# A change to a kernel

A Trainium2 kernel in Tile. Each change is traced through the code before it is run; then its result is given, and at the end why.

## The inputs

From the reference program:

~~~python
D_MODEL = 2048
BATCH = 1
SEQ = 256
DEPTH = 1
ATTN_HEADS = 8
ATTN_HEAD_DIM = 128
ATTN_WIDTH = ATTN_HEADS * ATTN_HEAD_DIM
MOBA_BLOCK = 256
MOBA_TOPK = 3
MOBA_Q_CHUNK = 32
RWKV_HEAD_DIM = 64
RWKV_WIDTH = D_MODEL - ATTN_WIDTH
RWKV_HEADS = RWKV_WIDTH // RWKV_HEAD_DIM
DECAY_LORA = 96
AAA_LORA = 96
GATE_LORA = 256
RWKV_GN_EPS = RWKV_HEAD_DIM * 1e-5
PEER_HEADS = 8
PEER_NKEYS = 128
PEER_EXPERTS = PEER_NKEYS * PEER_NKEYS
PEER_DKEY = 256
PEER_HALF = PEER_DKEY // 2
PEER_TOPK = 16
PEER_TOK_CHUNK = 128
RMS_EPS = 1e-6
NEG = -1e30
RWKV_COLS = 3 * RWKV_WIDTH + DECAY_LORA + AAA_LORA + GATE_LORA
IN_COLS = 3 * ATTN_WIDTH + RWKV_COLS
kernel_name = "hymba_moba_rwkv7_peer_block"
_drawn_inputs = setup_inputs
def setup_inputs(seed: int = 0) -> dict:
    key = jax.random.key(seed)
    ks = jax.random.split(key, 22)
    f32 = jnp.float32
    nrm = lambda kk, shape, sc: jax.random.normal(kk, shape, f32) * sc
    L = DEPTH
    return {
        'x': nrm(ks[0], (BATCH, SEQ, D_MODEL), 1.0),
        'norm1_g': 1.0 + nrm(ks[1], (L, D_MODEL), 0.02),
        'w_in': nrm(ks[2], (L, D_MODEL, IN_COLS), D_MODEL ** -0.5),
        'rwkv_mu': jax.random.uniform(ks[3], (L, RWKV_COLS), f32),
        'rwkv_w0': jnp.tile(jnp.linspace(-6.0, -1.0, RWKV_HEAD_DIM, dtype=f32), RWKV_HEADS)[None]
                   + nrm(ks[4], (L, RWKV_WIDTH), 0.1),
        'rwkv_w2': nrm(ks[5], (L, DECAY_LORA, RWKV_WIDTH), 0.1 * DECAY_LORA ** -0.5),
        'rwkv_a0': nrm(ks[6], (L, RWKV_WIDTH), 0.5),
        'rwkv_a2': nrm(ks[7], (L, AAA_LORA, RWKV_WIDTH), AAA_LORA ** -0.5),
        'rwkv_g2': nrm(ks[8], (L, GATE_LORA, RWKV_WIDTH), GATE_LORA ** -0.5),
        'rwkv_k_k': 0.85 + nrm(ks[9], (L, RWKV_WIDTH), 0.02),
        'rwkv_k_a': 1.0 + nrm(ks[10], (L, RWKV_WIDTH), 0.02),
        'rwkv_r_k': nrm(ks[11], (L, RWKV_HEADS, RWKV_HEAD_DIM), 0.1),
        'rwkv_ln_g': 1.0 + nrm(ks[12], (L, RWKV_WIDTH), 0.02),
        'rwkv_ln_b': nrm(ks[13], (L, RWKV_WIDTH), 0.02),
        'w_out': nrm(ks[14], (L, ATTN_WIDTH + RWKV_WIDTH, D_MODEL), D_MODEL ** -0.5),
        'norm2_g': 1.0 + nrm(ks[15], (L, D_MODEL), 0.02),
        'peer_wq': nrm(ks[16], (L, D_MODEL, PEER_HEADS * PEER_DKEY), D_MODEL ** -0.5),
        'peer_sub_keys': nrm(ks[17], (L, PEER_HEADS, 2, PEER_NKEYS, PEER_HALF), PEER_HALF ** -0.5),
        'peer_u': nrm(ks[18], (L, PEER_EXPERTS, D_MODEL), D_MODEL ** -0.5),
        'peer_v': nrm(ks[19], (L, PEER_EXPERTS, D_MODEL), PEER_HEADS ** -0.5),
        'final_g': 1.0 + nrm(ks[20], (D_MODEL,), 0.02),
    }
def setup_inputs(seed=0):
    import zlib
    import numpy as np
    out = dict(_drawn_inputs(seed))
    spreads = {}
    factors = {'rwkv_w2': 7.986,
     'rwkv_k_k': 43.116,
     'rwkv_k_a': 3.342,
     'rwkv_ln_g': 9.62,
     'rwkv_ln_b': 17.092,
     'final_g': 23.649,
     'norm2_g': 10.425}
    for name, (base, spread) in spreads.items():
        noise = np.random.default_rng([zlib.crc32(name.encode()), seed]).standard_normal(out[name].shape)
        drawn = base * np.exp(spread * noise) if base else spread * noise
        out[name] = __import__('jax').numpy.asarray(drawn.astype(out[name].dtype))
    for name, factor in factors.items():
        out[name] = (out[name] * factor).astype(out[name].dtype)
    return out
~~~

## The kernel

This version passes the check below. Parts that the changes do not touch are left out, as marked.

~~~python
import math
from contextlib import ExitStack
import numpy as np
import concourse.bass as bass
import concourse.tile as tile
from concourse import mybir
from concourse._compat import with_exitstack
F32 = mybir.dt.float32
F32R = mybir.dt.float32r
BF16 = mybir.dt.bfloat16
I32 = mybir.dt.int32
U32 = mybir.dt.uint32
AF = mybir.ActivationFunctionType
ALU = mybir.AluOpType
AX = mybir.AxisListType
PSUM = bass.MemoryType.PSUM
DRAM = bass.MemoryType.DRAM
P = 128
S = 256
D = 2048
KT = D // P
HK = KT // 2
AH = 8
RJ = 8
CH = 64
NC = S // CH
LOR = 96
EPS = 1e-6
GN_EPS = 64 * 1e-5
CDEC = math.exp(-0.5)
NKEY = 128
TOPK = 16
NEXP = NKEY * NKEY
BIG = -1e30
C_N1, C_N2, C_NF = 0, 16, 32
C_MR, C_MK, C_MV, C_MW, C_MA, C_MG = 48, 56, 64, 72, 73, 74
C_W0, C_A0, C_KK, C_KA, C_RK, C_LG, C_LB = 76, 84, 92, 100, 108, 116, 124
NCOL = 132
K_ID, K_BO, K_ONE = 0, 128, 256
K_MSK = 384
K_LV = K_MSK + 320
K_M1T = K_LV + 6 * 128
K_HM = K_M1T + 128
K_RS = K_HM + 128
K_AL = K_RS + NC * (CH + 1)
K_IO = K_AL + 512
K_E = K_IO + 128
K_SU = K_E + 128
NK = K_SU + 128
C0, C1, MID, DN = 28, 28, 51, 2
B1, BM = C0 * 128, (C0 + C1) * 128
BT = BM + (NKEY - DN + 1) * 128
ROW = 257
def consts():
# ... lines 55 to 80 left out
    c[:, K_IO:K_IO + P] = np.arange(P)[None]
    c[:, K_E:K_E + P] = p[:, None] * NKEY + np.arange(P)[None]
    c[:, K_SU:K_SU + P] = p[:, None] < p[None]
    return c
def col128(a):
    return np.asarray(a).reshape(-1, P).T
def blocks(w, width):
    n = w.shape[1] // width
    return np.ascontiguousarray(w.reshape(2, HK, P, n, width).transpose(3, 0, 2, 1, 4))
def pack(x, norm1_g, w_in, rwkv_mu, rwkv_w0, rwkv_w2, rwkv_a0, rwkv_a2, rwkv_g2,
         rwkv_k_k, rwkv_k_a, rwkv_r_k, rwkv_ln_g, rwkv_ln_b, w_out, norm2_g,
         peer_wq, peer_sub_keys, peer_u, peer_v, final_g):
    A = lambda a: np.asarray(a)
# ... lines 94 to 107 left out
    u = A(peer_u)[0]
    return {
        "x": np.ascontiguousarray(A(x)[0].reshape(S, KT, P).transpose(2, 1, 0)),
        "cols": cols,
# ... lines 112 to 122 left out
        "wq": blocks(A(peer_wq)[0], P),
        "sk": np.ascontiguousarray(A(peer_sub_keys)[0].transpose(3, 0, 1, 2).reshape(P, 16, NKEY)),
        "u": np.ascontiguousarray(u.reshape(NKEY, NKEY, 2, HK, P).transpose(1, 2, 4, 3, 0)),
        "v": np.ascontiguousarray(A(peer_v)[0].reshape(NKEY, NKEY, D)),
    }
_INS = ["x", "cols", "consts", "w_lora", "w_gate", "w_rkv", "w_qkv", "w2", "a2", "g2",
        "x_rows", "final_g", "w_out", "wq", "sk", "u", "v"]
@with_exitstack
def block_kernel(ctx: ExitStack, tc: tile.TileContext, x, cols, consts, w_lora, w_gate, w_rkv, w_qkv,
                 w2, a2, g2, x_rows, final_g, w_out, wq, sk, u, v, out, dbg=None, stage=9):
    nc = tc.nc
    dbg = dbg or {}
    T = S
    BW = 8 * S
    SYNC = mybir.DependencyInfo(mybir.DependencyClass.Sync, mybir.DependencyReason.DATA)
    cp = ctx.enter_context(tc.tile_pool(name="cp", bufs=1))
    dp = ctx.enter_context(tc.tile_pool(name="dp", bufs=1, space=DRAM))
    raws = ctx.enter_context(tc.tile_pool(name="raws", bufs=3))
    spl = ctx.enter_context(tc.tile_pool(name="spl", bufs=2))
    mp = ctx.enter_context(tc.tile_pool(name="mp", bufs=1))
    gate_d = dp.tile([P, KT, BW], F32, name="gate_d")
    rows_d = dp.tile([BT, ROW], F32, name="rows_d")
    h_d = dp.tile([S, D], F32, name="h_d")
    def cc(base, j=0):
        return cs[:, base + j:base + j + 1]
    halves = []
    for i in range(2):
        halves += [(w_lora[m, i].rearrange("p k c -> p (k c)"), HK * LOR) for m in range(2)]
    ORDER = [("r", 0), ("r", 1)] + [x for j in range(2, RJ) for x in (("r", j), ("a", j - 2))] + [("a", AH - 2), ("a", AH - 1)]
    blocks_ = [(w_gate, m) for m in range(2)]
    for what, n in ORDER:
        blocks_ += [((w_rkv if what == "r" else w_qkv), 3 * n + i) for i in range(3)]
    halves += [(w[m, i].rearrange("p k c -> p (k c)"), HK * P) for w, m in blocks_ for i in range(2)]
    KP = (4, 5, 6, 7, 0, 1, 2, 3)
    halves += [(w_out[m, i].rearrange("p k c -> p (k c)"), 1024) for m in range(4) for i in KP]
    if stage >= 3:
        halves += [(wq[m, i].rearrange("p k c -> p (k c)"), HK * P) for m in range(KT) for i in range(2)]
        halves += [(u[m, i].rearrange("p k c -> p (k c)"), HK * P) for m in range(NKEY) for i in range(2)]
        halves += [(v[:, m, i * 1024:(i + 1) * 1024], HK * P) for m in range(NKEY - DN, NKEY) for i in range(2)]
    state = {"next": 0, "ready": [], "pools": [spl]}
    def prefetch():
        if state["next"] >= len(halves):
            return
        src, n = halves[state["next"]]
        state["next"] += 1
        raw = raws.tile([P, HK * P], F32, tag="raw", name="raw")
        nc.sync.dma_start(raw[:, :n], src)
        pool = state["pools"][state["next"] % len(state["pools"])]
        if isinstance(pool, tuple):
            hi, lo = pool
        else:
            hi = pool.tile([P, HK * P], F32R, tag="whi", name="whi")
            lo = pool.tile([P, HK * P], F32R, tag="wlo", name="wlo")
        nc.scalar.activation(hi[:, :n], raw[:, :n], AF.Copy)
        state["dve"] = nc.vector.tensor_tensor(lo[:, :n], raw[:, :n], hi[:, :n].bitcast(F32), op=ALU.subtract)
        state["ready"].append((hi, lo))
    def half():
        while len(state["ready"]) < 2 and state["next"] < len(halves):
            prefetch()
        return state["ready"].pop(0)
    def gemm_half(ps, width, xh, xl, kts, first, last):
        hi, lo = half()
        for k, kt in enumerate(kts):
            a, b = hi[:, k * width:(k + 1) * width], lo[:, k * width:(k + 1) * width]
            nc.tensor.matmul(ps, a, xh(kt), start=first and k == 0, stop=False)
            nc.tensor.matmul(ps, a, xl(kt), start=False, stop=False)
            state["mm"] = nc.tensor.matmul(ps, b, xh(kt), start=False, stop=last and k == HK - 1)
            if k % 4 == 3:
                yield
    def together(pss, width, xh, xl):
        for i in range(2):
            for ps in pss:
                yield from gemm_half(ps, width, xh, xl, range(i * HK, (i + 1) * HK), i == 0, i == 1)
    def gemm(ps, width, xh, xl):
        for i in range(2):
            yield from gemm_half(ps, width, xh, xl, range(i * HK, (i + 1) * HK), i == 0, i == 1)
    def gemm_wide(ps, xk):
        for i in range(2):
            hi, lo = half()
            for k in range(HK):
                x_ = xk(i * HK + k)
                nc.tensor.matmul(ps.rearrange("p z t -> p (z t)"), hi[:, k * P:(k + 1) * P],
                                 x_.rearrange("p z t -> p (z t)"), start=i + k == 0, stop=False, skip_group_check=True)
                state["mm"] = nc.tensor.matmul(ps[:, 0, :], lo[:, k * P:(k + 1) * P], x_[:, 0, :], start=False,
                                               stop=i == 1 and k == HK - 1, skip_group_check=True)
                if k % 4 == 3:
                    yield
    def split(hi, lo, src):
        nc.scalar.activation(hi, src, AF.Copy)
        nc.vector.tensor_tensor(lo, src, hi.bitcast(F32), op=ALU.subtract)
    def split_scaled(hi, lo, src, col):
        nc.scalar.activation(hi, src, AF.Copy, scale=col)
        nc.vector.scalar_tensor_tensor(lo, src, col, hi.bitcast(F32), op0=ALU.mult, op1=ALU.subtract)
    TW = NC * (CH + 1)
    XB = 2
    RING = {"x": 4, "e": 12, "n": 6, "r": 3, "k": 3, "v": 3, "y": 2, "b": 2}
    def tmp(name, ring="e"):
        return w1.tile([P, TW], F32, tag="t" + ring, bufs=RING[ring], name=name)
    eps_t = cp.tile([P, 1], F32, name="eps_t")
    nc.vector.memset(eps_t, EPS)
    warm1 = cp.tile([P, 1], F32, name="warm1")
    nc.scalar.activation(warm1, eps_t, AF.Sqrt)
    cs = cp.tile([P, NCOL], F32, name="cs")
    nc.sync.dma_start(cs, cols)
    xT = mp.tile([P, KT, S], F32, tag="mh", name="xT")
    ml = mp.tile([P, KT, S], F32R, tag="ml", name="ml")
# ... lines 229 to 234 left out
    kb = cp.tile([P, 384], F32, name="kb")
    ident, bones, ones = kb[:, 0:128], kb[:, 128:256], kb[:, 256:384]
    xps = ExitStack()
    xp = xps.enter_context(tc.tile_pool(name="xp", bufs=1))
    ph1 = ExitStack()
    p1 = ph1.enter_context(tc.tile_pool(name="p1", bufs=1))
    w1 = ph1.enter_context(tc.tile_pool(name="w1", bufs=1))
    pps = ExitStack()
    pp = pps.enter_context(tc.tile_pool(name="pp", bufs=1, space=PSUM))
    BANKS = {"gm": 2, "mm": 1, "pw": 1, "px": 1, "pc": 1, "ch": 2}
    def bank(tag, shape=None):
        return pp.tile(shape or [P, S], F32, tag=tag, bufs=BANKS[tag], name="ps_" + tag)
    xh = xp.tile([P, KT, S], F32R, tag="xh", name="xh")
    xl = xp.tile([P, KT, S], F32R, tag="xl", name="xl")
    xhk, xlk = (lambda kt: xh[:, kt, :]), (lambda kt: xl[:, kt, :])
    rstd1 = p1.tile([P, S], F32, name="rstd1")
    for kt in range(KT):
        split_scaled(xh[:, kt, :], xl[:, kt, :], xT[:, kt, :], cc(C_N1, kt))
    def spread(dst, sums, make):
        ps = bank("mm")
        for t in range(2):
            r_ = make([P, 2])
            nc.vector.tensor_reduce(r_[:, 0:1], sums[t], axis=AX.X, op=ALU.add)
            nc.scalar.activation(r_[:, 0:1], r_[:, 0:1], AF.Sqrt, scale=1.0 / D, bias=eps_t)
            nc.vector.reciprocal(r_[:, 1:2], r_[:, 0:1])
            dg = make([P, P])
            nc.vector.tensor_scalar(dg, ident, r_[:, 1:2], None, op0=ALU.mult)
            yield
            nc.tensor.matmul(ps[:, t * P:(t + 1) * P], ones, dg, start=(t == 0), stop=(t == 1), skip_group_check=True)
        nc.scalar.activation(dst, ps, AF.Copy)
# ... lines 265 to 269 left out
    def first_norm():
        ps = bank("mm")
        with tc.issue_after(state["mm"].ins):
            nc.tensor.matmul(ps, ones, rstd1, start=True, stop=True)
        sd1 = tmp("sd1", "x")[:, :S]
        nc.scalar.activation(sd1, ps, AF.Sqrt, scale=1.0 / D, bias=eps_t)
        nc.vector.reciprocal(rstd1, sd1)
    mh = mp.tile([P, KT, S], F32R, tag="mh", name="mh")
    kr = p1.tile([P, NK - 384], F32, name="kr")
    def kc(base, n):
        return kr[:, base - 384:base - 384 + n]
    bo64 = p1.tile([P, P], F32, name="bo64")
    gneps = p1.tile([P, 1], F32, name="gneps")
    nc.vector.memset(gneps, GN_EPS)
    lor = p1.tile([P, 4, S], F32, name="lor")
    zt = p1.tile([P, ROW], F32, name="zt")
    nc.gpsimd.memset(zt, 0.0)
    wms = [p1.tile([P, NC, CH], F32, name=f"wm{i}") for i in range(1, 6)]
    for w in wms:
        nc.gpsimd.memset(w, 0.0)
    W = lambda name, shape, bufs=1: w1.tile(shape, F32, tag=name, bufs=bufs, name=name)
    def c4(t):
        return t.rearrange("p (c t) -> p c t", c=NC)
# ... lines 293 to 298 left out
    def bd(dst, src):
        nc.gpsimd.tensor_tensor(dst.rearrange("p c (h t) -> p c h t", h=2),
                                src.unsqueeze(2).to_broadcast([P, NC, 2, CH]), hm4, op=ALU.mult)
    def mixed(ps, width, mucol, dst):
        ext = tmp("ext", "x")[:, :S + 1]
        nc.gpsimd.memset(ext[:width, 0:1], 0.0)
        nc.vector.tensor_tensor(ext[:width, 1:], ps[:width], rstd1[:width], op=ALU.mult)
        df = tmp("df", "x")[:, :S]
        nc.gpsimd.tensor_tensor(df[:width], ext[:width, :S], ext[:width, 1:], op=ALU.subtract)
        nc.vector.scalar_tensor_tensor(dst, df[:width], mucol[:width], ext[:width, 1:], op0=ALU.mult, op1=ALU.add)
    def rwkv(j, r, k, vv):
# ... lines 310 to 388 left out
        M = W("M", [P, NC, 320], 2)
# ... lines 390 to 398 left out
        XT = W("XT", [P, NC, CH], 2)
# ... lines 400 to 411 left out
        for i in range(1, 6):
# ... lines 413 to 418 left out
            X = W("X", [P, NC, CH], XB)
# ... lines 420 to 434 left out
        XB_ = W("XB", [P, NC, 128], 2)
        bd(XB_, XT)
        y = tmp("y", "y")[:, :S]
        Z = None
        for c in range(NC):
# ... lines 440 to 458 left out
            if c < NC - 1:
# ... lines 460 to 470 left out
                Z = Zn
# ... lines 472 to 505 left out
    def attn(h, qkv):
# ... lines 507 to 511 left out
        R = W("M", [P, NC, 320], 2).rearrange("p a b -> p (a b)")
# ... lines 513 to 556 left out
    def clear(n):
        for _ in range(n):
            i = len(zero)
            if i < BM // P // 8:
                zero.append(nc.sync.dma_start(gv[:, 8 * i:8 * i + 8, :], zt.unsqueeze(1).to_broadcast([P, 8, ROW])))
    def products():
        pss = [bank(b, [P, S]) for b in ("pw", "px")]
        for n, _ in enumerate(together([ps[:LOR] for ps in pss], LOR, xhk, xlk)):
# ... lines 565 to 571 left out
        for n, _ in enumerate(gemm(psg[1], P, xhk, xlk)):
# ... lines 573 to 580 left out
        def pair(j):
            got = []
            for i, mu in enumerate((C_MR, C_MK, C_MV)):
                ps = bank("gm")
                yield from gemm(ps, P, xhk, xlk)
                dst = tmp("rkv"[i], "rkv"[i])[:, :S]
                mixed(ps, P, cc(mu, j), dst)
                if j == 0 and i == 0:
                    nc.scalar.activation(lor[:, 2:4, :], lor[:, 2:4, :], AF.Sigmoid)
                    nc.scalar.activation(lor[:LOR, 0, :], lor[:LOR, 0, :], AF.Tanh)
                got.append(dst)
            live.append(rwkv(j, *got))
        def head(h):
            got = []
            for i in range(3):
                ps = bank("gm")
                yield from gemm(ps, P, xhk, xlk)
                dst = tmp("qkv"[i] + "a", "rkv"[i])[:, :S]
                nc.vector.tensor_tensor(dst, ps, rstd1, op=ALU.mult)
                got.append(dst)
            live.append(attn(h, got))
            clear(1)
        for k, (what, n) in enumerate(ORDER):
            while len(live) > 4:
                step_all()
            if what == "a":
                state["pools"] = [spl]
            yield from (pair if what == "r" else head)(n)
    def step_all(most=4):
        for g in list(live[:most]):
            if next(g, 0) == 0:
                live.remove(g)
    def deal(main):
        for _ in main:
            step_all()
    deal(products())
    def output():
        for m in range(4):
            pss = [bank("gm" if m % 2 == 0 else ("pw", "px")[t], [P, 512]) for t in range(2)]
            for n, kp in enumerate(KP):
                if m == 0 and n == 4:
                    yield "attention"
                hi, lo = half()
                for q in range(2):
                    kt = 2 * kp + q
                    for t in range(2):
                        ts_ = slice(t * P, (t + 1) * P)
                        first, last = n == 0 and q == 0, n == 7 and q == 1
                        wh, wl = hi[:, q * 512:(q + 1) * 512], lo[:, q * 512:(q + 1) * 512]
                        nc.tensor.matmul(pss[t], mh[:, kt, ts_], wh, start=first, stop=False)
# ... lines 631 to 633 left out
            yield m, pss
    while any(g.__name__ == "rwkv" for g in live):
        step_all()
    outs = output()
    for got in outs:
        if got == "attention":
            break
        step_all()
    while live:
        step_all()
    ph1.close()
    xps.close()
    if stage < 2:
        pps.close()
        return
    ap_ = ctx.enter_context(tc.tile_pool(name="ap", bufs=16))
    spl3 = ctx.enter_context(tc.tile_pool(name="spl3", bufs=1))
    state["pools"] = [spl, spl, spl3]
    sps = ExitStack()
    sp = sps.enter_context(tc.tile_pool(name="sp", bufs=1))
    def big(name, dt=F32, shape=None):
        t = ap_.tile([P, BW], dt, tag="A", name=name)
        if shape is None:
            return t
        n = shape[0] * shape[1]
        return t[:, :n].rearrange("p (a b) -> p a b", a=shape[0])
    def chunked(name, n, width, dt=F32):
        per = BW // width
        tiles = [big(f"{name}{i}", dt, (min(per, n - i * per), width)) for i in range(-(-n // per))]
        return lambda k: tiles[k // per][:, k % per, :]
    def small(name, dt=F32):
        return sp.tile([P, S], dt, tag="s", bufs=4, name=name)
    ht = [big(f"h{t}") for t in range(2)]
    for t in range(2):
        nc.sync.dma_start(ht[t], x_rows[t * P:(t + 1) * P, :])
    hg = chunked("hg", KT, S)
    yhk, ylk = chunked("yh", KT, S, F32R), chunked("yl", KT, S, F32R)
    jk = big("jk")
    ssq = sp.tile([P, 2, 4], F32, name="ssq")
    def turned(m):
        for kk in range(4 * m, 4 * m + 4):
            ps = bank("mm")
            for t in range(2):
                nc.tensor.transpose(ps[:, t * P:(t + 1) * P], ht[t][:, kk * P:(kk + 1) * P], ident)
            nc.scalar.activation(hg(kk), ps, AF.Copy, scale=cc(C_N2, kk))
            split(yhk(kk), ylk(kk), hg(kk))
            yield
    for got in outs:
# ... lines 682 to 686 left out
        for t in range(2):
            nc.vector.tensor_tensor(ht[t][:, cs_], ht[t][:, cs_], pss[t], op=ALU.add)
            nc.scalar.activation(jk[:, t * 512:(t + 1) * 512], ht[t][:, cs_], AF.Square, accum_out=ssq[:, t, m:m + 1])
            nc.gpsimd.dma_start(h_d[t * P:(t + 1) * P, cs_], ht[t][:, cs_])
        live.append(turned(m))
    while live:
        step_all()
    if "h" in dbg:
        for t in range(2):
            nc.sync.dma_start(dbg["h"][t], ht[t])
    if stage < 3:
        sps.close()
        pps.close()
        return
    rstd2 = sp.tile([P, S], F32, name="rstd2")
    live.append(spread(rstd2, [ssq[:, t, :] for t in range(2)], lambda sh: small("sp2")[:, :sh[1]]))
    iota = sp.tile([P, P], F32, name="iota")
    nc.sync.dma_start(iota, consts[:, K_IO:K_IO + P])
    nx = [mp.tile([P, HK, 2, S], F32R, tag=tag, name="nx") for tag in ("mh", "ml")]
    nk = lambda kt: nx[kt // HK][:, kt % HK]
    sck = [chunked(f"sc{t}", 16, NKEY) for t in range(2)]
    def scores(b, ps):
        skb = sp.tile([P, NKEY], F32, tag="skb", bufs=2, name="skb")
        nc.gpsimd.dma_start(skb, sk[:, b, :])
        qt = small("qt")
        nc.vector.tensor_tensor(qt, ps, rstd2, op=ALU.mult)
        xn = small("xn")
        nc.vector.tensor_tensor(xn, hg(b), rstd2, op=ALU.mult)
        split(nk(b)[:, 0, :], nk(b)[:, 1, :], xn)
        yield
        ps = bank("pc", [P, 2, NKEY])
        for t in range(2):
            nc.tensor.matmul(ps[:, t, :], qt[:, t * P:(t + 1) * P], skb, start=(t == 0),
                             stop=(t == 1), skip_group_check=True)
        for t in range(2):
            nc.scalar.activation(sck[t](b), ps[:, t, :], AF.Copy)
        scored["n"] = b + 1
        yield
    def top16(vals, idx, src, scratch):
        nc.vector.max(out=vals[:, 0:8], in_=src)
        nc.vector.max_index(out=idx[:, 0:8], in_max=vals[:, 0:8], in_values=src)
        nc.vector.match_replace(out=scratch, in_to_replace=vals[:, 0:8], in_values=src, imm_value=-3.0e38)
        nc.vector.max(out=vals[:, 8:16], in_=scratch)
        nc.vector.max_index(out=idx[:, 8:16], in_max=vals[:, 8:16], in_values=scratch)
    chosen = {}
    b4 = [P, 4, 16, 16]
    tks = [big(f"topk{t}") for t in range(2)]
    sv_of = lambda t: tks[t][:, 0:256].rearrange("p (a k) -> p a k", a=16)
    si_of = lambda t: tks[t][:, 256:512].bitcast(U32).rearrange("p (a k) -> p a k", a=16)
    def firsts():
        for b in range(16):
            for t in (1, 0):
                while scored["n"] <= b:
                    yield 0
                scr = small("scr")
                top16(sv_of(t)[:, b, :], si_of(t)[:, b, :], sck[t](b), scr[:, :NKEY])
                yield 1.6
    scored, finding = {"n": 0}, firsts()
    def queries():
        for b in range(16):
            ps = bank("gm")
            yield from gemm(ps, P, yhk, ylk)
            live.append(scores(b, ps))
    credit = 0.0
    for _ in queries():
        step_all()
        credit = min(credit + 0.3, 2.0)
        if credit > 0:
            credit -= next(finding, 0)
    while live:
        step_all()
    def choose(t):
        tk, sv, si = tks[t], sv_of(t), si_of(t)
        sif = tk[:, 512:768].rearrange("p (a k) -> p a k", a=16)
        m = lambda i: tk[:, 768 + i * P:768 + (i + 1) * P].rearrange("p (h k) -> p h k", h=8)
        best, bi, e, kx, kf = m(0), m(1).bitcast(U32), m(2), m(3).bitcast(U32), m(4)
        pk = big("pick")
        pick, tr = (pk[:, 384 * i:384 * i + 384].rearrange("p (a b) -> p a b", a=3) for i in range(2))
        m3 = lambda i: pick[:, i, :].rearrange("p (h k) -> p h k", h=8)
        nc.vector.tensor_copy(sif, si)
        sv4 = sv.rearrange("p (h z) k -> p h z k", z=2)
        sif4 = sif.rearrange("p (h z) k -> p h z k", z=2)
        oh = big("oh")[:, 0:1024].rearrange("p (h s k) -> p h s k", h=4, s=16)
        for h in range(0, 8, 4):
            nc.vector.tensor_tensor(oh, sv4[:, h:h + 4, 0, :].unsqueeze(3).to_broadcast(b4),
# ... lines 772 to 779 left out
        sm = sp.tile([P, 8, 1], F32, tag="sm", bufs=2, name="sm")
# ... lines 781 to 785 left out
        for z in (1, 0):
            if z == 0:
                nc.vector.tensor_scalar(kx, bi, 4, None, op0=ALU.logical_shift_right)
            else:
                nc.vector.tensor_scalar(kx, bi, 15, None, op0=ALU.bitwise_and)
            nc.vector.tensor_copy(kf, kx)
# ... lines 792 to 804 left out
        nc.scalar.activation(tr, pt, AF.Copy)
        chosen[t] = tr
        yield 0.1
    NB = 4
    act = [sp.tile([P, P], F32, name=f"act{t}") for t in range(2)]
    def table(t):
        while 0 not in chosen or 1 not in chosen:
            yield 0
        tr = chosen[t]
        b3 = [P, NB, P]
        col = lambda i, n: tr[:, i, n:n + NB].unsqueeze(2).to_broadcast(b3)
        row = iota.unsqueeze(1).to_broadcast(b3)
        made = {}
        def marks(n):
            ob = big("ob")
            o1, o2, og = (ob[:, i * NB * P:(i + 1) * NB * P].rearrange("p (n k) -> p n k", n=NB) for i in range(3))
            nc.vector.tensor_tensor(o2, row, col(1, n), op=ALU.is_equal)
            yield 0.78
            nc.vector.tensor_tensor(o1, row, col(0, n), op=ALU.is_equal)
            made[n] = o1, o2, og
            yield 0.78
        def weighted(n, i):
            _, o2, og = made[n]
            nc.scalar.activation(og[:, i, :], o2[:, i, :], AF.Copy, scale=tr[:, 2, n + i:n + i + 1])
        def sums(q, gc):
            nc.sync.dma_start(gate_d[:, t * 8 + q, :], gc.rearrange("p a t b -> p (a t b)"))
            w = big("mt")[:, 0:1024].rearrange("p (a t b) -> p a t b", t=8, b=8)
            nc.gpsimd.tensor_tensor(w, gc[:, :, 0:8], gc[:, :, 8:16], op=ALU.add)
            for k in (4, 2):
                nc.gpsimd.tensor_tensor(w[:, :, 0:k], w[:, :, 0:k], w[:, :, k:2 * k], op=ALU.add)
            a_ = act[t].rearrange("p (a b) -> p a b", b=8)
            if q:
                nc.gpsimd.tensor_tensor(w[:, :, 0], w[:, :, 0], w[:, :, 1], op=ALU.add)
                nc.gpsimd.tensor_tensor(a_, a_, w[:, :, 0], op=ALU.add)
            else:
                nc.gpsimd.tensor_tensor(a_, w[:, :, 0], w[:, :, 1], op=ALU.add)
        gcs, late = {}, []
        def product(n):
            o1, _, og = made.pop(n)
            ps = bank(("pw", "px")[n // NB % 2], [P, NB, P])
            for i in range(NB):
                nc.tensor.matmul(ps[:, i, :], o1[:, i, :], og[:, i, :], start=True, stop=True, skip_group_check=True)
                if i % 2:
                    yield 0.02
            late.append((ps, n))
        def taken():
            ps, n = late.pop(0)
            q, k = n // 16, n % 16
            if q not in gcs:
                gcs[q] = big(f"gc{q % 2}").rearrange("p (a t b) -> p a t b", t=16, b=8)
            nc.scalar.activation(gcs[q][:, :, k:k + NB].rearrange("p a t b -> p t a b"),
                                 ps.rearrange("p t (a b) -> p t a b", b=8), AF.Copy)
            if k == 16 - NB:
                sums(q, gcs.pop(q))
        for n in range(0, P + 2 * NB, NB):
            if n < P:
                yield from marks(n)
            if NB <= n <= P:
                for i in range(NB):
                    weighted(n - NB, i)
                yield 0.02
            if late:
                taken()
                yield 0.02
            if 2 * NB <= n:
                yield from product(n - 2 * NB)
        while late:
            taken()
            yield 0.02
        chosen[t, "table"] = True
    place = cp.tile([P, P], I32, name="place")
    behind = cp.tile([P, 1], I32, name="behind")
    eint = sp.tile([P, P], I32, name="eint")
    nblk = cp.tile([P, 1], I32, name="nblk")
    def places():
        while not ((0, "table") in chosen and (1, "table") in chosen):
            yield 0
        V = nc.vector
        wk, we = big("wk"), big("we")
        nc.sync.dma_start(we[:, 0:256], consts[:, K_E:K_E + 256])
        enum, upper = we[:, 0:128], we[:, 128:256]
# ... lines 886 to 889 left out
        tot = sp.tile([P, 4], F32, name="tot")
        off = sp.tile([P, 8], F32, name="off")
        for t in range(2):
            V.tensor_scalar(m[t], act[t], 0.0, None, op0=ALU.is_gt)
            V.memset(m[t][:, NKEY - DN:], 0.0)
        V.tensor_tensor(both, m[0], m[1], op=ALU.mult)
        yield 0.8
        for t in range(2):
            V.tensor_tensor(alone[t], m[t], both, op=ALU.subtract)
            V.tensor_tensor_scan(sums[t], ones, alone[t], 0.0, op0=ALU.mult, op1=ALU.add)
            V.tensor_copy(tot[:, t:t + 1], sums[t][:, P - 1:P])
            yield 0.9
        def ranks(cols):
            a, n = cols
            ps = bank("pc", [P, 2, 4])
            nc.tensor.matmul(ps[:, 0, 0:n], upper, tot[:, a:a + n], start=True, stop=True, skip_group_check=True)
            nc.tensor.matmul(ps[:, 1, 0:n], ones, tot[:, a:a + n], start=True, stop=True, skip_group_check=True)
            return ps
        ps = ranks((0, 2))
        yield 0.3
        V.tensor_copy(off[:, 0:2], ps[:, 0, 0:2])
        V.tensor_tensor(mid, m[0], m[1], op=ALU.max)
        un, sum_u, rank_u = both, m[0], m[1]
        V.tensor_scalar(un, mid, -1.0, 1.0, op0=ALU.mult, op1=ALU.add)
        V.memset(un[:, NKEY - DN:], 0.0)
        V.tensor_tensor_scan(sum_u, ones, un, 0.0, op0=ALU.mult, op1=ALU.add)
        V.tensor_copy(tot[:, 3:4], sum_u[:, P - 1:P])
        yield 1.2
        for t, n, base in ((0, C0, 0), (1, C1, B1)):
            V.scalar_tensor_tensor(rank[t], sums[t], off[:, t:t + 1], alone[t], op0=ALU.add, op1=ALU.subtract)
            V.scalar_tensor_tensor(inside[t], rank[t], float(n * P), alone[t], op0=ALU.is_lt, op1=ALU.mult)
            V.tensor_tensor(mid, mid, inside[t], op=ALU.subtract)
            V.scalar_tensor_tensor(tmp_ if t else pos, rank[t], float(base), inside[t], op0=ALU.add, op1=ALU.mult)
            if t:
                V.tensor_tensor(pos, pos, tmp_, op=ALU.add)
            yield 2.6
        V.tensor_tensor_scan(sums[2], ones, mid, 0.0, op0=ALU.mult, op1=ALU.add)
        V.tensor_copy(tot[:, 2:3], sums[2][:, P - 1:P])
        ps = ranks((2, 2))
        yield 0.5
        V.tensor_copy(off[:, 2:4], ps[:, 0, 0:2])
        V.tensor_copy(off[:, 4:6], ps[:, 1, 0:2])
        V.scalar_tensor_tensor(rank[2], sums[2], off[:, 2:3], mid, op0=ALU.add, op1=ALU.subtract)
        V.scalar_tensor_tensor(tmp_, rank[2], float(BM), mid, op0=ALU.add, op1=ALU.mult)
        V.tensor_tensor(pos, pos, tmp_, op=ALU.add)
        V.tensor_tensor(off[:, 3:4], off[:, 3:4], off[:, 4:5], op=ALU.add)
        V.scalar_tensor_tensor(rank_u, sum_u, off[:, 3:4], un, op0=ALU.add, op1=ALU.subtract)
        V.scalar_tensor_tensor(tmp_, rank_u, float(BM), un, op0=ALU.add, op1=ALU.mult)
        V.tensor_tensor(pos, pos, tmp_, op=ALU.add)
        V.tensor_copy(place, pos)
        V.tensor_scalar(off[:, 6:7], off[:, 4:5], 127.0, None, op0=ALU.add)
        V.tensor_copy(nblk, off[:, 6:7])
        V.tensor_scalar(nblk, nblk, 7, None, op0=ALU.logical_shift_right)
        V.tensor_copy(eint, enum)
        V.tensor_tensor(off[:, 7:8], off[:, 4:5], off[:, 5:6], op=ALU.add)
        V.scalar_tensor_tensor(off[:, 7:8], enum[:, 0:1], 1.0 / NKEY, off[:, 7:8], op0=ALU.mult, op1=ALU.add)
        V.tensor_scalar(off[:, 7:8], off[:, 7:8], float(BM), None, op0=ALU.add)
        V.tensor_copy(behind, off[:, 7:8])
        chosen["places"] = True
        yield 2
    As, gts, done = [], {}, []
    hid = {"n": 0}
    def gates_of(g):
        if g not in gts and g < NKEY // 8:
            gts[g] = big(f"gt{g % 3}").rearrange("p (q t) -> p q t", q=KT)
            nc.sync.dma_start(gts[g], gate_d[:, :, g * P:(g + 1) * P])
        return gts.get(g)
    rows = {}
    def gated(i2):
        if i2 % 7 == 0:
            rows[0] = big("at")
            n = min(7, NKEY - i2)
            nc.vector.tensor_copy(rows[0][:, 0:n * ROW].rearrange("p (n c) -> p n c", c=ROW)[:, :, T].bitcast(I32),
                                  eint[:, i2:i2 + n])
        g = gates_of(i2 // 8)
        if i2 % 8 == 1:
            gates_of(i2 // 8 + 1)
            gates_of(i2 // 8 + 2)
            gts.pop(i2 // 8 - 1, None)
        at = rows[0][:, i2 % 7 * ROW:(i2 % 7 + 1) * ROW]
        k = i2 % 8
        nc.vector.tensor_tensor(at[:, 0:T].rearrange("p (q t) -> p q t", q=KT),
                          As[i2 // 8][:, k, :].rearrange("p (q t) -> p q t", q=KT),
                          g.rearrange("p q (t b) -> p q t b", b=8)[:, :, :, k], op=ALU.mult)
        return at
    def into_rows(src, where):
        s_ = nc.gpsimd.indirect_dma_start(
            out=rows_d, out_offset=bass.IndirectOffsetOnAxis(ap=where, axis=0), in_=src, in_offset=None)
        for z_ in done:
            tc.declare_no_dep(s_.ins, z_.ins, reason="other rows")
        for z_ in zero:
            tc.add_manual_dep(s_.ins, z_.ins.name, SYNC, reason="zeros first")
        done.append(s_)
    def scatter():
        while "places" not in chosen:
            yield 0
        for g in range(3):
            gates_of(g)
        zr = big("zr")[:, 0:ROW]
        nc.gpsimd.memset(zr, 0.0)
        into_rows(zr, behind)
        yield 0
        for i2 in range(NKEY - DN):
            while hid["n"] <= i2:
                yield 0
            at = gated(i2)
            into_rows(at, place[:, i2:i2 + 1])
            yield 2.0
    summed = []
    def gelu():
        part, dst, i2 = summed.pop()
        state["gelu"] = nc.scalar.activation(dst, part, AF.Gelu)
        hid["n"] = i2 + 1
    def hidden():
        for i2 in range(NKEY):
            if i2 % 8 == 0:
                As.append(big(f"A{i2 // 8}").rearrange("p (e t) -> p e t", e=8))
            ps = bank("gm", [P, 2, S])
            wide = gemm_wide(ps, nk)
            next(wide)
            if summed:
                gelu()
            yield
            yield from wide
            part = small("part")
            nc.scalar.activation(part, ps[:, 1, :], AF.Copy)
            nc.vector.tensor_tensor(part, part, ps[:, 0, :], op=ALU.add)
            summed.append((part, As[-1][:, i2 % 8, :], i2))
        gelu()
    def both_choices():
        yield from finding
        for t in (1, 0):
            yield from choose(t)
    def tables():
        for t in (1, 0):
            yield from table(t)
        yield from places()
    STEP = 1.44
    beside = [[both_choices(), 0.6, 0.0], [tables(), 0.45, 0.0], [scatter(), 1.0, 0.0]]
    def run(b, most=None):
        while b[2] > 0 and (most is None or most > 0):
            c = next(b[0], None)
            if c is None:
                b[1], b[2] = 0, 0
                return
            b[2] -= c
            if c == 0:
                b[2] = min(b[2], 0)
                return
    for n, _ in enumerate(hidden()):
        for b in beside:
            b[2] = min(b[2] + STEP * b[1], 2 * STEP)
            run(b)
    for b in beside:
        for _ in b[0]:
            pass
    vf = v.rearrange("a b d -> (a b) d")
    acc = [None] * 8
    for b, tag in zip((0, 1, 4, 5, 2, 3, 6, 7), ("mm", "pw", "px", "pc", "ch", "ch", "gm", "gm")):
        acc[b] = bank(tag, [P, 512])
    u_end = state["dve"]
    sps.close()
    vp = ctx.enter_context(tc.tile_pool(name="vp", bufs=1))
    def halves_of(at):
        ah = vp.tile([P, T], F32R, tag="ah", bufs=3, name="ah")
        al_ = vp.tile([P, T], F32R, tag="al_", bufs=3, name="al_")
        split(ah, al_, at)
        return ah, al_
    def products_of(t, q, ah, al_, vh, vl, first, end):
        ps, ts_ = acc[t * 4 + q], slice(t * P, (t + 1) * P)
        nc.tensor.matmul(ps, ah[:, ts_], vh, start=first, stop=False, skip_group_check=True)
        nc.tensor.matmul(ps, ah[:, ts_], vl, start=False, stop=False, skip_group_check=True)
        nc.tensor.matmul(ps, al_[:, ts_], vh, start=False, stop=end, skip_group_check=True)
    def rows_at(row, k=0):
        if k % 7 == 0:
            rows[1] = big("ag")
        ag = rows[1][:, k % 7 * ROW:(k % 7 + 1) * ROW]
        rd = nc.sync.dma_start(ag, rows_d[row:row + P, :] if isinstance(row, int) else rows_d[bass.ds(row, P), :])
        return ag, rd
    def gather(ag):
        raw = big("vraw")
        nc.gpsimd.indirect_dma_start(out=raw, out_offset=None, in_=vf,
                                     in_offset=bass.IndirectOffsetOnAxis(ap=ag[:, T:ROW].bitcast(I32), axis=0))
        return raw
    def divided(ag, raw):
        ah, al_ = halves_of(ag[:, 0:T])
        hi, lo = big("vhi", F32R), big("vlo", F32R)
        split(hi, lo, raw)
        return ah, al_, hi, lo
    def block(tiles, ah, al_, hi, lo, end):
        for t in tiles:
            for q in range(4):
                sl = slice(q * 512, (q + 1) * 512)
                products_of(t, q, ah, al_, hi[:, sl], lo[:, sl], False, end)
    for i2 in range(NKEY - DN, NKEY):
        with tc.issue_after(state["gelu"].ins), tc.issue_after(u_end.ins):
            ah, al_ = halves_of(gated(i2)[:, 0:T])
        for i in range(2):
            hi, lo = half()
            for t in range(2):
                for q in range(2):
                    sl = slice(q * 512, (q + 1) * 512)
                    products_of(t, i * 2 + q, ah, al_, hi[:, sl], lo[:, sl], i2 == NKEY - DN, False)
    order = []
    for i in range(max(C0, C1, -(-MID // 2))):
        for n, row, tiles in ((2 * i, BM, (0, 1)), (i, 0, (0,)), (2 * i + 1, BM, (0, 1))):
            if n < {BM: MID, 0: C0}[row]:
                order.append((row + n * P, tiles))
        if i >= 4:
            order.append((B1 + (i - 4) * P, (1,))) if i - 4 < C1 else None
    order += [(B1 + n * P, (1,)) for n in range(max(0, max(C0, C1, -(-MID // 2)) - 4), C1)]
    assert len(order) == len(set(order)) == C0 + C1 + MID
    ends = {t: max(k for k, (_, ts) in enumerate(order) if t in ts) for t in range(2)}
    read, raws_, cut = [], [], []
    for k in range(len(order) + 5):
        if k < len(order):
            ag, rd = rows_at(order[k][0], k)
            if k < 6:
                for s_ in done:
                    tc.add_manual_dep(rd.ins, s_.ins.name, SYNC, reason="rows")
            read.append(ag)
        if 1 <= k <= len(order):
            raws_.append(gather(read[k - 1]))
        if 3 <= k < len(order) + 3:
            cut.append(divided(read[k - 3], raws_[k - 3]))
        if k == 12:
            warm = vp.tile([P, 1], F32, name="warm")
# ... lines 1117 to 1121 left out
        if k == 40:
            count = nc.values_load(nblk[0:1, 0:1], min_val=0, max_val=NKEY - DN,
                                   skip_runtime_bounds_check_because="a count of at most 16384 experts in blocks of 128")
            with tc.For_i(MID, count, 1) as i:
                rows[2] = rows[1]
                ag, _ = rows_at(i * P + BM)
                rows[1] = rows[2]
                block((0, 1), *divided(ag, gather(ag)), False)
    gf = mp.tile([P, D], F32, tag="ml", name="gf")
    nc.gpsimd.dma_start(gf, final_g.rearrange("(o d) -> o d", o=1).to_broadcast([P, D]))
    yr = mp.tile([P, 2, D], F32, tag="mh", name="yr")
    nc.sync.dma_start(yr, h_d.rearrange("(t p) d -> p t d", p=P))
    ss3 = vp.tile([P, 2, 4], F32, name="ss3")
    zs = [big(f"z{t}") for t in range(2)]
    def last(t):
        r3 = vp.tile([P, 2], F32, tag="r3", bufs=2, name="r3")
        nc.vector.tensor_reduce(r3[:, 0:1], ss3[:, t, :], axis=AX.X, op=ALU.add)
        nc.scalar.activation(r3[:, 0:1], r3[:, 0:1], AF.Sqrt, scale=1.0 / D, bias=eps_t)
        nc.vector.reciprocal(r3[:, 1:2], r3[:, 0:1])
        for m in (0, 2, 1, 3):
            sl = slice(m * 512, (m + 1) * 512)
            if m < 2:
                nc.scalar.activation(yr[:, t, sl], zs[t][:, sl], AF.Copy, scale=r3[:, 1:2])
            else:
                nc.vector.tensor_scalar(yr[:, t, sl], zs[t][:, sl], r3[:, 1:2], None, op0=ALU.mult)
            nc.sync.dma_start(out[t * P:(t + 1) * P, sl], yr[:, t, sl])
    def times_g(t, m, eng):
        sl = slice(m * 512, (m + 1) * 512)
        eng.tensor_tensor(zs[t][:, sl], yr[:, t, sl], gf[:, sl], op=ALU.mult)
    for t in range(2):
        for m in range(4):
            yc = yr[:, t, m * 512:(m + 1) * 512]
            nc.vector.tensor_tensor(yc, yc, acc[t * 4 + m], op=ALU.add)
            sq = big("sq3")[:, :512]
            nc.scalar.activation(sq, yc, AF.Square, accum_out=ss3[:, t, m:m + 1])
            if m < 3:
# ... lines 1158 to 1161 left out
def kernel(**inputs):
# ... lines 1163 to 1168 left out
    for name in _INS:
        a = packed[name]
        arrays[f"in_{name}_dram"] = a
        args.append(nc.dram_tensor(f"in_{name}_dram", a.shape, mybir.dt.from_np(a.dtype), kind="ExternalInput").ap())
    out = nc.dram_tensor("out_0_dram", (S, D), F32, kind="ExternalOutput").ap()
# ... lines 1174 to 1179 left out
~~~

## The check

Each version is built for the chip and then run in the instruction-level simulator with its race detector on. The run must end, and the outputs must be finite and agree with the reference within bounds. A version can fail by a data race, a semaphore race, a deadlock, NaN or inf, wrong values, a read of memory that it has not written, or a refusal by the build. The simulator fills memory that was never written with NaN and refuses most reads of bytes that still belong to an earlier tile. Tile gives a tile its slot at its first write; tiles of one tag take their slots in the order in which the code first writes them, while other ready work may be reordered; a deadlock over slots is found when the kernel is built.

## Change 1, to the kernel above

~~~diff
--- before.py
+++ after.py
@@ -137,7 +137,7 @@
     SYNC = mybir.DependencyInfo(mybir.DependencyClass.Sync, mybir.DependencyReason.DATA)
     cp = ctx.enter_context(tc.tile_pool(name="cp", bufs=1))
     dp = ctx.enter_context(tc.tile_pool(name="dp", bufs=1, space=DRAM))
-    raws = ctx.enter_context(tc.tile_pool(name="raws", bufs=3))
+    raws = ctx.enter_context(tc.tile_pool(name="raws", bufs=4))
     spl = ctx.enter_context(tc.tile_pool(name="spl", bufs=2))
     mp = ctx.enter_context(tc.tile_pool(name="mp", bufs=1))
     gate_d = dp.tile([P, KT, BW], F32, name="gate_d")
@@ -662,7 +662,7 @@
         tiles = [big(f"{name}{i}", dt, (min(per, n - i * per), width)) for i in range(-(-n // per))]
         return lambda k: tiles[k // per][:, k % per, :]
     def small(name, dt=F32):
-        return sp.tile([P, S], dt, tag="s", bufs=4, name=name)
+        return sp.tile([P, S], dt, tag="s", bufs=3, name=name)
     ht = [big(f"h{t}") for t in range(2)]
     for t in range(2):
         nc.sync.dma_start(ht[t], x_rows[t * P:(t + 1) * P, :])
@@ -698,16 +698,18 @@
         sps.close()
         pps.close()
         return
-    rstd2 = sp.tile([P, S], F32, name="rstd2")
+    tks = [big(f"topk{t}") for t in range(2)]
+    rstd2 = tks[0][:, 1408:1408 + S]
     live.append(spread(rstd2, [ssq[:, t, :] for t in range(2)], lambda sh: small("sp2")[:, :sh[1]]))
     iota = sp.tile([P, P], F32, name="iota")
     nc.sync.dma_start(iota, consts[:, K_IO:K_IO + P])
     nx = [mp.tile([P, HK, 2, S], F32R, tag=tag, name="nx") for tag in ("mh", "ml")]
     nk = lambda kt: nx[kt // HK][:, kt % HK]
     sck = [chunked(f"sc{t}", 16, NKEY) for t in range(2)]
+    skb_ = big("skb").rearrange("p (b k) -> p b k", b=16)
+    nc.gpsimd.dma_start(skb_, sk)
     def scores(b, ps):
-        skb = sp.tile([P, NKEY], F32, tag="skb", bufs=2, name="skb")
-        nc.gpsimd.dma_start(skb, sk[:, b, :])
+        skb = skb_[:, b, :]
         qt = small("qt")
         nc.vector.tensor_tensor(qt, ps, rstd2, op=ALU.mult)
         xn = small("xn")
@@ -730,7 +732,6 @@
         nc.vector.max_index(out=idx[:, 8:16], in_max=vals[:, 8:16], in_values=scratch)
     chosen = {}
     b4 = [P, 4, 16, 16]
-    tks = [big(f"topk{t}") for t in range(2)]
     sv_of = lambda t: tks[t][:, 0:256].rearrange("p (a k) -> p a k", a=16)
     si_of = lambda t: tks[t][:, 256:512].bitcast(U32).rearrange("p (a k) -> p a k", a=16)
     def firsts():
@@ -868,9 +869,11 @@
                 yield 0.02
             if 2 * NB <= n:
                 yield from product(n - 2 * NB)
+            if n >= P:
+                yield 1.56
         while late:
             taken()
-            yield 0.02
+            yield 1.56
         chosen[t, "table"] = True
     place = cp.tile([P, P], I32, name="place")
     behind = cp.tile([P, 1], I32, name="behind")
@@ -899,6 +902,7 @@
             V.tensor_tensor_scan(sums[t], ones, alone[t], 0.0, op0=ALU.mult, op1=ALU.add)
             V.tensor_copy(tot[:, t:t + 1], sums[t][:, P - 1:P])
             yield 0.9
+        yield 4
         def ranks(cols):
             a, n = cols
             ps = bank("pc", [P, 2, 4])
@@ -925,22 +929,26 @@
             yield 2.6
         V.tensor_tensor_scan(sums[2], ones, mid, 0.0, op0=ALU.mult, op1=ALU.add)
         V.tensor_copy(tot[:, 2:3], sums[2][:, P - 1:P])
+        yield 4
         ps = ranks((2, 2))
-        yield 0.5
+        yield 1.5
         V.tensor_copy(off[:, 2:4], ps[:, 0, 0:2])
         V.tensor_copy(off[:, 4:6], ps[:, 1, 0:2])
         V.scalar_tensor_tensor(rank[2], sums[2], off[:, 2:3], mid, op0=ALU.add, op1=ALU.subtract)
         V.scalar_tensor_tensor(tmp_, rank[2], float(BM), mid, op0=ALU.add, op1=ALU.mult)
         V.tensor_tensor(pos, pos, tmp_, op=ALU.add)
+        yield 1.5
         V.tensor_tensor(off[:, 3:4], off[:, 3:4], off[:, 4:5], op=ALU.add)
         V.scalar_tensor_tensor(rank_u, sum_u, off[:, 3:4], un, op0=ALU.add, op1=ALU.subtract)
         V.scalar_tensor_tensor(tmp_, rank_u, float(BM), un, op0=ALU.add, op1=ALU.mult)
         V.tensor_tensor(pos, pos, tmp_, op=ALU.add)
         V.tensor_copy(place, pos)
+        yield 1.5
         V.tensor_scalar(off[:, 6:7], off[:, 4:5], 127.0, None, op0=ALU.add)
         V.tensor_copy(nblk, off[:, 6:7])
         V.tensor_scalar(nblk, nblk, 7, None, op0=ALU.logical_shift_right)
         V.tensor_copy(eint, enum)
+        yield 1.0
         V.tensor_tensor(off[:, 7:8], off[:, 4:5], off[:, 5:6], op=ALU.add)
         V.scalar_tensor_tensor(off[:, 7:8], enum[:, 0:1], 1.0 / NKEY, off[:, 7:8], op0=ALU.mult, op1=ALU.add)
         V.tensor_scalar(off[:, 7:8], off[:, 7:8], float(BM), None, op0=ALU.add)
@@ -981,10 +989,14 @@
             tc.add_manual_dep(s_.ins, z_.ins.name, SYNC, reason="zeros first")
         done.append(s_)
     def scatter():
-        while "places" not in chosen:
+        while not ((0, "table") in chosen and (1, "table") in chosen):
             yield 0
         for g in range(3):
             gates_of(g)
+            for _ in range(6):
+                yield 0
+        while "places" not in chosen:
+            yield 0
         zr = big("zr")[:, 0:ROW]
         nc.gpsimd.memset(zr, 0.0)
         into_rows(zr, behind)
@@ -994,8 +1006,8 @@
                 yield 0
             at = gated(i2)
             into_rows(at, place[:, i2:i2 + 1])
-            yield 2.0
-    summed = []
+            yield 2.3
+    summed, early = [], []
     def gelu():
         part, dst, i2 = summed.pop()
         state["gelu"] = nc.scalar.activation(dst, part, AF.Gelu)
@@ -1015,6 +1027,11 @@
             nc.scalar.activation(part, ps[:, 1, :], AF.Copy)
             nc.vector.tensor_tensor(part, part, ps[:, 0, :], op=ALU.add)
             summed.append((part, As[-1][:, i2 % 8, :], i2))
+            if i2 == NKEY - 1:
+                at = gated(NKEY - DN)[:, 0:T]
+                eh = big("eh", F32R)
+                split(eh[:, 0:T], eh[:, T:2 * T], at)
+                early.append((eh[:, 0:T], eh[:, T:2 * T]))
         gelu()
     def both_choices():
         yield from finding
@@ -1050,9 +1067,13 @@
     u_end = state["dve"]
     sps.close()
     vp = ctx.enter_context(tc.tile_pool(name="vp", bufs=1))
+    pairs = {"n": 0}
     def halves_of(at):
-        ah = vp.tile([P, T], F32R, tag="ah", bufs=3, name="ah")
-        al_ = vp.tile([P, T], F32R, tag="al_", bufs=3, name="al_")
+        k = pairs["n"] % 4
+        if k == 0:
+            pairs["at"] = big("hl", F32R)
+        pairs["n"] += 1
+        ah, al_ = (pairs["at"][:, (2 * k + z) * T:(2 * k + z + 1) * T] for z in range(2))
         split(ah, al_, at)
         return ah, al_
     def products_of(t, q, ah, al_, vh, vl, first, end):
@@ -1082,8 +1103,11 @@
                 sl = slice(q * 512, (q + 1) * 512)
                 products_of(t, q, ah, al_, hi[:, sl], lo[:, sl], False, end)
     for i2 in range(NKEY - DN, NKEY):
-        with tc.issue_after(state["gelu"].ins), tc.issue_after(u_end.ins):
-            ah, al_ = halves_of(gated(i2)[:, 0:T])
+        if early:
+            ah, al_ = early.pop()
+        else:
+            with tc.issue_after(state["gelu"].ins), tc.issue_after(u_end.ins):
+                ah, al_ = halves_of(gated(i2)[:, 0:T])
         for i in range(2):
             hi, lo = half()
             for t in range(2):
~~~

### Trace

1. Hunks in order.
- `raws` bufs 3 to 4: +4 KiB of SBUF.
- Tag "s" 4 to 3: −1 KiB.
- `tks` moves earlier; `rstd2` becomes `tks[0][:, 1408:1664]`; tag "skb" goes, and one big `skb_` holds all of `sk`.
- `table` and `places` gain yields.
- `scatter` loads gates 0 to 2 before "places", and its cost goes 2.0 to 2.3.
- `hidden` makes `eh` at `i2 == NKEY - 1` through `gated(126)`.
- `halves_of` packs four pairs into a tag-A tile "hl" instead of tags "ah" and "al_".
- The tail loop takes `early.pop()` first.

2. Does the second phase still fit?
- `raws` 16384, `spl` 16384, `mp` 32768, `ap` 16 × 8192 = 131072, `spl3` 8192: 204800.
- `cp`, rounded to 32 bytes: 32 + 32 + 544 + 1536 + 512 + 32 + 32 = 2720.
- `sp`: ssq 32, s 3072, iota 512, sm 64, act 1024, eint 512, tot 32, off 32 = 5280.
- The sum is 212800. The Trainium skill's SBUF page gives about 208 KiB usable, so almost nothing remains. Net growth is 1 KiB.
- The left-out lines might hold further small tiles, so the margin is thin rather than proven. For phase one the total cannot be formed; its growth is 4 KiB.

3. Is `rstd2` safe inside `tks[0]`? Values take 0:256, indices 256:512, `sif` 512:768, and `m(0)` to `m(4)` 768:1408, so 1408:1664 is disjoint from every printed slice. The writer is `nc.scalar.activation(dst, ps, AF.Copy)` in `spread`. Its generator ends within three `step_all` calls, and `scores(0)` is appended only after four yields of `gemm`. The write therefore precedes the first read `nc.vector.tensor_tensor(qt, ps, rstd2...)`, and all reads are emitted before `choose`. Closed.

4. `skb_`: `sk` is [128, 16, 128], which fills 2048 columns under the same index `b`. The one DMA precedes every matmul on `skb_[:, b, :]`. Slots of tag A by then: ht 2, hg 2, yh 2, yl 2, jk 1, tks 2, skb 1, sc 2 = 14 of 16. This closes on the count.

5. Can three "s" slots starve? `spread` holds one `r_` and one `dg`, with `dg` awaiting its matmul. In `scores`, `qt` crosses a yield while `xn` is consumed before it; `scr` ends within one step. That is at most two or three at once, and in `scores` only `qt` crosses a yield. In `hidden`, `part` crosses to the next trip, and `gelu()` for it is emitted before the next `small("part")`; `scr` is the second. No printed chain needs four. Whether `choose` takes small tiles is left out.

6. Earlier gates: does `scatter` read `gate_d` too soon? Each `sums` emits its store before `chosen[t, "table"] = True`, and `scatter` awaits both flags, so Tile sees the stores first. Slots: 3 gates + `wk` + `we` leave 11 for `As`, enough through `i2` = 87. After "places", `wk` and `we` are dead, and `zr` ends before `at` begins. A gate is popped only after its last use (`i2 % 8 == 1`). No certain cycle appears.

7. The yields in `places` split no PSUM use dangerously: `ranks` takes bank "pc", whose earlier printed user, `scores`, is drained by `while live`. `tot` columns are written before each matmul. The extra yields only move emission.

8. `gated(NKEY - DN)` inside `hidden`: is expert 126 ready? On trip 127 `gelu()` for 126 follows `next(wide)`, so `As[15][:, 6, :]` is written. Since 126 % 7 = 0, `rows[0] = big("at")` is replaced and indices for 126 and 127 are filled. Question: is `scatter` still inside an older `rows[0]`? If it were at, say, 121, its next `at` would come from the new tile, with column T of slot 2 unwritten.

9. Pacing decides that.
- Queries grant 64 × 0.3 = 19.2, about 12 of 32 firsts; the other 20 cost 32, at 0.864 per trip 37 trips.
- One table costs 49.92 + 0.64 + 0.62 + 1.28 + 3.12 + 1.56 = 57.14; two take 114.3 / 0.648 = 176 trips.
- `places` up to its flag costs 22.8, 35 trips.
- `scatter` needs 126 × 2.3 / 1.44 = 201 trips.
- Total about 449 of 512, plus the two `choose` calls. They may cost about 54 together before `scatter` runs late.
- The deciding yields of `choose` are left out. The printed sum leaves room, but not a wide one.

10. If caught up, the end holds: `hid["n"]` is 126 after the first part of trip 126, so entry 125 can be emitted in trips 126 and 127, before the early code, which stands after trip 127's last yield. `rows[0]` is then free to change. In the tail, `gated(127)` uses slot 1 of that tile, whose gate 15 is still in `gts`.

11. "hl": pair k takes columns 512k to 512k + 511, k = 0 to 3, so the last ends at 2048. Expert 127 takes pair 0. By k = 40, `divided` has run 38 times, so the counter is 39 and the dynamic loop body uses pair 3 of an existing outer tile. Both halves are written by `split` before the loop's matmuls, and the next pair opens a new tile, so no later read meets that area. The back edge is a full barrier by default. Order 0 takes pair 1, with no overlap.

12. Slots in the tail at k = 40: one `ag`, two raws, about six hi/lo, one `hl`, plus four in the loop: 14 of 16. `eh` lives in `ap`, so `sps.close()` does not touch it. F32R halves feed the matmul from SBUF at the former shapes [128, 256].

13. Weighing: no printed line gives a certain fault. The riskiest new access is `gated(NKEY - DN)` replacing `rows[0]` while `scatter` may be unfinished; the pacing sum closes it only if `choose` is cheap enough. A late `scatter` would read an unwritten index column. Second comes the thin space margin. The forecast is a pass, with real doubt.

Verdict before the run: it passes the check (chance of passing: 57 in 100).

### Result

The version read memory that it had not written, or went out of bounds.

~~~text
RuntimeError: Attempt to read data for sbuf tensor at_16600 (id: 2329) accessed memory that's potentially conflicting with
  - A10_13696 (line 655, id: 1956)
~~~

## Trying a fix

Step 8's question, weighed in steps 9 and 13: `at_16600` fits the tile that `gated(NKEY - DN)` puts in `rows[0]`; a late `scatter` then reads its unfilled column T, where `A10_13696` lay. The experts 126 and 127 need a holder of their own, whatever the pacing.

~~~diff
--- before.py
+++ after.py
@@ -965,8 +965,9 @@
     rows = {}
     def gated(i2):
+        own = 3 if i2 >= NKEY - DN else 0
         if i2 % 7 == 0:
-            rows[0] = big("at")
+            rows[own] = big("at")
             n = min(7, NKEY - i2)
-            nc.vector.tensor_copy(rows[0][:, 0:n * ROW].rearrange("p (n c) -> p n c", c=ROW)[:, :, T].bitcast(I32),
+            nc.vector.tensor_copy(rows[own][:, 0:n * ROW].rearrange("p (n c) -> p n c", c=ROW)[:, :, T].bitcast(I32),
                                   eint[:, i2:i2 + n])
         g = gates_of(i2 // 8)
@@ -975,5 +976,5 @@
             gates_of(i2 // 8 + 2)
             gts.pop(i2 // 8 - 1, None)
-        at = rows[0][:, i2 % 7 * ROW:(i2 % 7 + 1) * ROW]
+        at = rows[own][:, i2 % 7 * ROW:(i2 % 7 + 1) * ROW]
         k = i2 % 8
         nc.vector.tensor_tensor(at[:, 0:T].rearrange("p (q t) -> p q t", q=KT),
~~~

Every row that `scatter` emits now lies in a tile opened by its own `i2 % 7 == 0` trip, with all seven index columns filled; 126 and 127 share key 3. The risk is slots: with `scatter` past 87, five `A` tiles, about four gates, two `at` and `eh` make about 12 of 16, which leaves room. A much later `scatter` could deadlock, but a slot freed by `A10` speaks against that. A pass is likely. Chance of passing: 85 in 100.

The patched version passed the check.

The result bears out the shared `rows[0]`: once 126 and 127 have key 3, the read is gone. It cures the fault and keeps the early `eh`. The price is an `at` tile held until `gated(127)`, beside `scatter`'s own. "need a holder of their own" is too strong, since ordering the call after `scatter` would serve too; "Every row" overlooks `zr`, which its memset fills. The slot reserve was not measured, and the patched version was not run on a chip.

## Why change 1 failed

The code decides it: whoever replaces the current tile decides which index columns get filled, and `into_rows` reads all 257 columns of a row. In the passing kernel `gated(126)` stood after `for b in beside: for _ in b[0]: pass`, which finishes `scatter`. A chip would be harmed (not run): stale bits become the index that `gather` takes from `ag[:, T:ROW].bitcast(I32)`.

The trace in hindsight. Step 8 found the failing path, with an example slot inside the failing range (121 % 7 = 2; the message does not tell which slot was read), but steps 9 and 13 let an estimate close it: "The printed sum leaves room". The pacing does fix the order in which steps are emitted, but a sum that lacks the yields of `choose` does not show that order. No printed line makes `hidden` wait for `scatter`, while the drain loop after `hidden` exists to finish generators that are still running.

The sum recounts correctly: 37 + 176 + 35 + 201 = 449 of 512, leaving 63 trips, or 63 × 0.864 = 54.4 units for both `choose` calls. It assumes that no trip goes idle. `run` drops what is left of `b[2]` on every zero yield, so nothing is saved for later, and `yield 2.3` in place of 2.0 itself moved `scatter` from about 175 trips to 201. Step 10's "If caught up" was never shown, and the patched version no longer depends on it for the index columns.

Step 2's space doubt did not materialise: the failing version reached its run, and the patch touches no pool size, so the patched version keeps the same margin.

To carry over. When a change calls a helper that replaces a shared current tile from a second generator, look for a line that orders it after the first generator's last use, or give the second caller a tile of its own; where only pacing sets the order, count every yield exactly, since an estimate with costs left out does not show it.
